# A change to a kernel

A Trainium2 kernel in Tile for eight cores. Each change is traced through the code before it is run; then its result is given, and at the end why.

## The reference

~~~python
import jax, jax.numpy as jnp
from jax import lax
import numpy as np
D_MODEL = 1024
BATCH = 1
SEQ = 512
DEPTH = 1
EPS = 1e-6
SGU_CHUNK = 128
SGU_GROUPS = 8
SGU_WIDTH = D_MODEL
SGU_GROUP_DIM = SGU_WIDTH // SGU_GROUPS
GLA_HEADS = 4
GLA_DK = D_MODEL // 2
GLA_DV = D_MODEL
GLA_HEAD_DK = GLA_DK // GLA_HEADS
GLA_HEAD_DV = GLA_DV // GLA_HEADS
GLA_LOWRANK = 16
GLA_GATE_NORMALIZER = 16.0
GLA_CHUNK = 64
D_FF = -(-(8 * D_MODEL) // (3 * 256)) * 256
IN_SIZES = (SGU_WIDTH, SGU_WIDTH, GLA_DK, GLA_DK, GLA_DV, GLA_DV, GLA_LOWRANK, D_MODEL, D_MODEL)
IN_COLS = 2 * SGU_WIDTH + 2 * GLA_DK + 2 * GLA_DV + GLA_LOWRANK + 2 * D_MODEL
kernel_name = "hybrid_gmlp_gla_gated_merge"
def rms_norm(x, w):
    xf = x.astype(jnp.float32)
    y = xf * lax.rsqrt(jnp.mean(xf * xf, axis=-1, keepdims=True) + EPS)
    return (y * w.astype(jnp.float32)).astype(x.dtype)
def layer_norm(x, w, b):
    xf = x.astype(jnp.float32)
    mu = jnp.mean(xf, axis=-1, keepdims=True)
    var = jnp.mean(jnp.square(xf - mu), axis=-1, keepdims=True)
    y = (xf - mu) * lax.rsqrt(var + EPS)
    return (y * w.astype(jnp.float32) + b.astype(jnp.float32)).astype(x.dtype)
def chunked_sgu(u, v, ln_w, ln_b, w_s, b_s):
    B, S, _ = v.shape
    n = S // SGU_CHUNK
    v = layer_norm(v, ln_w, ln_b)
    vc = v.reshape(B, n, SGU_CHUNK, SGU_GROUPS, SGU_GROUP_DIM)
    mask = jnp.tril(jnp.ones((SGU_CHUNK, SGU_CHUNK), dtype=bool))
    w = jnp.where(mask[None], w_s, jnp.zeros_like(w_s)).astype(v.dtype)
    mixed = jnp.einsum('gts,bnsgc->bntgc', w, vc) + b_s.T.astype(v.dtype)[:, :, None]
    return u * mixed.reshape(B, S, SGU_WIDTH)
def gla(q, k, v, gk, r, norm_w):
    out_dtype = q.dtype
    B, S, _ = q.shape
    n = S // GLA_CHUNK
    def heads(t, d):
        return t.astype(jnp.float32).reshape(B, n, GLA_CHUNK, GLA_HEADS, d).transpose(0, 3, 1, 2, 4)
    qh = heads(q, GLA_HEAD_DK) * (GLA_HEAD_DK ** -0.5)
    kh = heads(k, GLA_HEAD_DK)
    vh = heads(v, GLA_HEAD_DV)
    g = heads(gk, GLA_HEAD_DK)
    b = jnp.cumsum(g, axis=3)
    b_last = b[:, :, :, -1:, :]
    q_dec = qh * jnp.exp(b)
    k_dec = kh * jnp.exp(-b)
    k_end = kh * jnp.exp(b_last - b)
    mask = jnp.tril(jnp.ones((GLA_CHUNK, GLA_CHUNK), dtype=bool))
    scores = jnp.einsum('bhntd,bhnsd->bhnts', q_dec, k_dec)
    scores = jnp.where(mask, scores, 0.0)
    o_intra = jnp.einsum('bhnts,bhnsv->bhntv', scores, vh)
    kv = jnp.einsum('bhnsd,bhnsv->bhndv', k_end, vh)
    decay = jnp.exp(b_last[:, :, :, 0, :])
    def step(state, inp):
        dec, kv_n = inp
        return dec[..., None] * state + kv_n, state
    s0 = jnp.zeros((B, GLA_HEADS, GLA_HEAD_DK, GLA_HEAD_DV), jnp.float32)
    _, s_prev = lax.scan(step, s0, (jnp.moveaxis(decay, 2, 0), jnp.moveaxis(kv, 2, 0)))
    s_prev = jnp.moveaxis(s_prev, 0, 2)
    o = o_intra + jnp.einsum('bhntd,bhndv->bhntv', q_dec, s_prev)
    o = o * lax.rsqrt(jnp.mean(o * o, axis=-1, keepdims=True) + EPS) * norm_w.astype(jnp.float32)
    o = o.transpose(0, 2, 3, 1, 4).reshape(B, S, GLA_DV)
    return (o * jax.nn.silu(r.astype(jnp.float32))).astype(out_dtype)
def setup_float32(seed: int = 0) -> dict:
    key = jax.random.key(0)
    ks = jax.random.split(key, 24)
    L = DEPTH
    nrm = jax.random.normal
    def dense(k, fan_in, fan_out):
        return nrm(k, (L, fan_in, fan_out), jnp.float32) * fan_in ** -0.5
    def gain(k, d):
        return 1.0 + 0.05 * nrm(k, (L, d), jnp.float32)
    return {
        "x": nrm(ks[0], (BATCH, SEQ, D_MODEL), jnp.float32),
        "norm1_w": gain(ks[1], D_MODEL),
        "w_in": dense(ks[2], D_MODEL, IN_COLS),
        "b_in": 0.02 * nrm(ks[3], (L, IN_COLS), jnp.float32),
        "sgu_ln_w": gain(ks[4], SGU_WIDTH),
        "sgu_ln_b": 0.02 * nrm(ks[5], (L, SGU_WIDTH), jnp.float32),
        "sgu_w": 0.5 * SGU_CHUNK ** -0.5 * nrm(ks[6], (L, SGU_GROUPS, SGU_CHUNK, SGU_CHUNK), jnp.float32),
        "sgu_b": 1.0 + 0.1 * nrm(ks[7], (L, SGU_GROUPS, SGU_CHUNK), jnp.float32),
        "w_gk2": dense(ks[8], GLA_LOWRANK, GLA_DK),
        "b_gk": 0.1 * nrm(ks[9], (L, GLA_DK), jnp.float32),
        "gla_norm_w": gain(ks[10], GLA_HEAD_DV),
        "w_branch_a": dense(ks[11], SGU_WIDTH, D_MODEL),
        "w_branch_b": dense(ks[12], GLA_DV, D_MODEL),
        "w_out": dense(ks[13], D_MODEL, D_MODEL),
        "norm2_w": gain(ks[14], D_MODEL),
        "w_ffn_gate": dense(ks[15], D_MODEL, D_FF),
        "w_ffn_up": dense(ks[16], D_MODEL, D_FF),
        "w_ffn_down": dense(ks[17], D_FF, D_MODEL),
        "final_norm_w": 1.0 + 0.05 * nrm(ks[18], (D_MODEL,), jnp.float32),
    }
def reference_float32(x, norm1_w, w_in, b_in, sgu_ln_w, sgu_ln_b, sgu_w, sgu_b, w_gk2, b_gk,
              gla_norm_w, w_branch_a, w_branch_b, w_out, norm2_w, w_ffn_gate, w_ffn_up,
              w_ffn_down, final_norm_w):
    split_points = [int(s) for s in np.cumsum(IN_SIZES)[:-1]]
    h = x
    for l in range(DEPTH):
        xn = rms_norm(h, norm1_w[l])
        proj = xn @ w_in[l] + b_in[l]
        u, v, q, k, vg, r, g_lr, gate_a, gate_b = jnp.split(proj, split_points, axis=-1)
        ya = chunked_sgu(jax.nn.gelu(u), jax.nn.gelu(v), sgu_ln_w[l], sgu_ln_b[l], sgu_w[l], sgu_b[l])
        gk = jax.nn.log_sigmoid((g_lr @ w_gk2[l] + b_gk[l]).astype(jnp.float32)) / GLA_GATE_NORMALIZER
        yb = gla(q, k, vg, gk, r, gla_norm_w[l])
        merged = jax.nn.sigmoid(gate_a) * (ya @ w_branch_a[l]) + jax.nn.sigmoid(gate_b) * (yb @ w_branch_b[l])
        h = h + merged @ w_out[l]
        xn2 = rms_norm(h, norm2_w[l])
        h = h + (jax.nn.silu(xn2 @ w_ffn_gate[l]) * (xn2 @ w_ffn_up[l])) @ w_ffn_down[l]
    return rms_norm(h, final_norm_w)
_drawn_inputs = setup_float32
def setup_float32(seed=0):
    import zlib
    import numpy as np
    out = dict(_drawn_inputs(seed))
    spreads = {}
    factors = {'b_in': 3.514,
     'sgu_ln_w': 8.0,
     'sgu_ln_b': 38.011,
     'b_gk': 4.032,
     'gla_norm_w': 3.379,
     'sgu_b': 2.785,
     'norm2_w': 2.834}
    for name, (base, spread) in spreads.items():
        noise = np.random.default_rng([zlib.crc32(name.encode()), seed]).standard_normal(out[name].shape)
        drawn = base * np.exp(spread * noise) if base else spread * noise
        out[name] = __import__('jax').numpy.asarray(drawn.astype(out[name].dtype))
    for name, factor in factors.items():
        out[name] = (out[name] * factor).astype(out[name].dtype)
    return out
def setup_inputs():
    return {k: jnp.asarray(v).astype(jnp.bfloat16) for k, v in setup_float32(0).items()}
def reference(**inputs):
    out = reference_float32(**{k: v.astype(jnp.float32) for k, v in inputs.items()})
    return jax.tree.map(lambda v: v.astype(jnp.bfloat16), out)
~~~

## The kernel

This version passes the check below. Parts that the changes do not touch are left out, as marked.

~~~python
import concourse.bass as bass
from concourse import mybir
from concourse.replica_groups import get_cc_xor_peer_info
BF = mybir.dt.bfloat16
F32 = mybir.dt.float32
U8 = mybir.dt.uint8
AF = mybir.ActivationFunctionType
ALU = mybir.AluOpType
AX = mybir.AxisListType
ALL = ("core_a", "core_b", "hbm")
EPS = 1e-6
U0, V0, Q0, K0, VG0, R0, GL0, GA0, GB0 = 0, 1024, 2048, 2560, 3072, 4096, 5120, 5136, 6160
def input_shard_spec():
    return {
        "x": (None, ALL, None),
        "sgu_ln_w": (None, ALL),
        "sgu_ln_b": (None, ALL),
        "sgu_w": (None, ALL, None, None),
        "sgu_b": (None, ALL, None),
        "w_gk2": (None, None, ("core_a", "core_b")),
        "b_gk": (None, ("core_a", "core_b")),
        "gla_norm_w": (None, "hbm"),
# ... lines 23 to 31 left out
def kernel(tc, ins, outs):
# ... lines 33 to 41 left out
    ):
        banks = [pp.tile([128, 512], F32, name=f"bank{b}") for b in range(8)]
        turn = [0]
        def ps(shape=(128, 512), dtype=F32, b=None, col=0):
            if b is None:
                b = turn[0] % 8
                turn[0] += 1
            n = 1
            for d in shape[1:]:
                n *= d
            ap = banks[b][0:shape[0], col:col + (n if dtype == F32 else n // 2)]
            if dtype != F32:
                ap = ap.bitcast(dtype)
            return ap if len(shape) == 2 else ap.rearrange("p (a b) -> p a b", a=shape[1])
        def sbt(shape, dtype, name):
            return sb.tile(list(shape), dtype, name=name)
# ... lines 58 to 71 left out
        NS = 35
# ... lines 73 to 75 left out
        ):
            nsem = [0]
            def send(dst, src, sem=None, pat="R p f -> S p R f", **kw):
                if sem is None:
                    sem = cc.sems[nsem[0]]
                    nsem[0] += 1
                return sem, cc.remote_dma_broadcast_einops(dst, src, remote_sem=sem, repeat=pat, **kw)
            def gather(dst, src):
                sem, inc = send(dst, src)
                cc.wait_inc(sem, inc, acquire=[dst])
            def scatter(dst, src):
                sem, inc = send(dst, src.rearrange_multi_partition("(p s) f -> p s f", p=16), None, "R p s f -> S (R p) s f")
                cc.wait_inc(sem, inc, acquire=[dst])
            def gather2(dst, src, acc, part):
                if part[0] is None:
                    part[0] = send(dst, src)
                else:
                    sem, inc = part[0]
                    cc.wait_inc(sem, inc + send(dst, src, sem)[1], acquire=acc)
            def powneg(dst, src, n):
                g.tensor_tensor(dst, src, mhalf[:, 0:n], ALU.pow)
# ... lines 97 to 145 left out
            def win(dst, off, n=128):
                sp.dma_start(dst, w_in[:, bass.ds(off, n)].rearrange("(k p) c -> p k c", p=128))
            win(wv[:, :, 0:128], own + V0)
            win(wkk[:], kqoff)
            def fence(ap):
                sp.keepalive_nop([sp.lower_ap(ap)])
# ... lines 152 to 158 left out
            def late_win():
                fence(xs[3][:])
                win(wvg[:], own + VG0)
                sp.dma_start(wsg[:], ins["sgu_w"][0, 0])
                win(wu[:], own + U0)
                win(wr[:], own + R0)
                for j, n in enumerate(("gla_norm_w", "norm2_w", "sgu_ln_w", "sgu_ln_b")):
                    sp.dma_start(rowC[j:j + 1, :], ins[n][:, :])
            def late_win2():
                fence(kqo[:])
                win(wga[:], own + GA0)
                win(wgb[:], own + GB0)
                sp.dma_start(wb[:], ins["w_branch_b"][0].rearrange("(p k) c -> p k c", p=128))
                sp.dma_start(wa[:], ins["w_branch_a"][0].rearrange("(p k) c -> p k c", p=128))
            wd = sbt([128, 8, 2, 128], BF, "wd")
            wd2 = sbt([128, 6, 128], BF, "wd2")
            wg_ = [sbt([128, 4, 352], BF, f"wg{i}") for i in range(2)]
            wup = [sbt([128, 4, 352], BF, f"wup{i}") for i in range(2)]
            wf = sbt([128, 128], BF, "wf")
            def load_rows(after, dst, src):
                fence(after)
                sp.dma_start(dst, src)
            def load_gate(h_, after):
                load_rows(after, wg_[h_][:], ins["w_ffn_gate"][0].rearrange("(k p) c -> p k c", p=128)[:, 4 * h_:4 * h_ + 4])
            def load_up(h_, after):
                fence(after)
                sp.dma_start(wup[h_][:], ins["w_ffn_up"][0].rearrange("(k p) c -> p k c", p=128)[:, 4 * h_:4 * h_ + 4])
            wdv = ins["w_ffn_down"][0].rearrange("(r f) c -> f r c", r=8)
            def late_loads(after):
                fence(after)
                sp.dma_start(wd[:], wdv[0:256].rearrange("(p j) r c -> p r j c", j=2))
            def late_loads2(after):
                fence(after)
                sp.dma_start(wd2[:].rearrange("p s c -> p (s c)"), wdv[256:352].rearrange("(p s) r c -> r p (s c)", p=16))
                sp.dma_start(wf[:], ins["final_norm_w"].rearrange("(o c) -> o c", o=1).broadcast_to([128, 128]))
            warm = ps()
            def dummy(n, w=512):
                for _ in range(n):
                    pe.matmul(warm[:, 0:w], lhsT=wz[:, 0:128], rhs=wz[:, 0:w], start=True, stop=True)
# ... lines 198 to 228 left out
            def xscale(c):
                dve.tensor_scalar(xn[:, 128 * c:128 * c + 128], xo[:, 128 * c:128 * c + 128], rs[:], None, ALU.mult)
            def xtr(c):
                p = ps((128, 64, 2), BF)
                pe.transpose(p[:].rearrange("p t h -> p (t h)"), xn[:, 128 * c:128 * c + 128], ident)
                return p
            def xsend(c, p):
                dve.tensor_tensor(xs[c][:], p[:], w1T[:].rearrange("p (h c) -> p c h", h=2)[:, c:c + 1, :].broadcast_to([128, 64, 2]), ALU.mult)
                gather(xp[c][:], xs[c][:].rearrange("p t k -> p (t k)"))
# ... lines 238 to 250 left out
            def xtsend():
                xsem = cc.sems[nsem[0]]
                nsem[0] += 1
                cc.wait_inc(xsem, cc.remote_dma_broadcast_einops(xT_all[:], xraw[:], remote_sem=xsem, rearrange="R p S t -> S p R t"), acquire=[xT_all[:]])
            xpt = [xp[c][:].rearrange("p r (t k) -> p k (r t)", k=2) for c in range(4)]
            def X(k, r0, r1):
                return xpt[k % 4][:, k // 4, r0 * 64:r1 * 64]
            def tokmaj(psv, t, w, n, ks):
                for k in ks:
                    pe.matmul(psv, lhsT=X(k, 2 * t, 2 * t + 2), rhs=w[:, k, :n], start=False, stop=(k == 7 and t % 2 == 1))
            def colmaj(pst, w, i, ks=range(8)):
                for k in ks:
                    pe.matmul(pst[:, 0:256], lhsT=w[:, k, :], rhs=X(k, 4 * i, 4 * i + 4), start=(k == 0), stop=(k == 7))
            pv = [ps((128, 2, 144)) for _ in range(2)]
            pk = [ps((128, 256)) for _ in range(2)]
# ... lines 266 to 271 left out
            def vpiece(c):
                for t in range(4):
                    tokmaj(pv[t // 2][:, t % 2, :], t, wv, 144, (c, c + 4))
            def vbias(t):
                pe.matmul(pv[t // 2][:, t % 2, :], lhsT=ones[0:1, :], rhs=vrow[:], start=(t % 2 == 0), stop=False)
            def kpiece(c, i):
                colmaj(pk[i], wkk, i, (c, c + 4))
            def vget(h):
                dve.tensor_copy(gl[:, 2 * h:2 * h + 2, 0:16], pv[h][:, :, 128:144])
                act.activation(vsb[:, 2 * h:2 * h + 2, :], pv[h][:, :, 0:128], AF.Copy)
            def gelv(t):
                act.activation(gv[:, t, :], vsb[:, t, :], AF.Gelu_apprx_tanh, accum_out=st[:, 0, t:t + 1])
            def gsq(t):
                dve.scalar_tensor_tensor(junkD[:, 0:128], gv[:, t, :], 1.0, gv[:, t, :], ALU.mult, ALU.mult, accum_out=st[:, 1, t:t + 1])
            def gsqa(t):
                act.activation(junkA2[:], gv[:, t, :], AF.Square, accum_out=st[:, 1, t:t + 1])
# ... lines 288 to 326 left out
            CU, CR, CGA, CGB, CQ, CK = 0, 4, 5, 6, 7, 8
# ... lines 328 to 334 left out
            def kbev(i):
                dve.tensor_scalar(kqo[:, i * 256:i * 256 + 256], pk[i][:], bco[:, CQ:CQ + 1], None, ALU.add)
            def kqsend():
                sem = cc.sems[nsem[0]]
                nsem[0] += 1
                for arm in tc.SwitchCoreId([mybir.EngineType.Pool], n=128):
                    peer = get_cc_xor_peer_info(arm.logical, 1, node_id_4=arm.node_id_4)
                    dst = kq_all[:, arm.logical % 2, :]
                    cc.remote_dma(dst, kqo[:], remote_sem=sem, pid=peer.peer_pid, routing_id=peer.peer_routing_id, dma_engine_mask=peer.peer_dma_mask)
                    cc.remote_dma(dst, kqo[:], remote_sem=sem, pid=arm.pa.pnc, routing_id=arm.pa.rid, dma_engine_mask=peer.peer_dma_mask)
                cc.wait_inc(sem, 32, acquire=[kq_all[:]])
# ... lines 346 to 355 left out
            def cumsum(h):
                for t in (2 * h, 2 * h + 1):
                    pe.matmul(pct[:, t, :], lhsT=spl[:, t, :], rhs=tri[:], start=True, stop=True)
                    pe.matmul(pcs[:, t, 0:3], lhsT=spl[:, t, :], rhs=cols[:], start=True, stop=True)
# ... lines 360 to 363 left out
            H = (slice(0, 256), slice(256, 512))
# ... lines 365 to 368 left out
            def decay(i):
                dve.tensor_tensor(kdec[:, H[i]], kb[:, H[i]], enb[:, H[i]], ALU.mult)
                dve.tensor_tensor(qdec[:, H[i]], qb[:, H[i]], eb[:, H[i]], ALU.mult)
            pke = [None]
            pvg = [None] * 2
            def vgmm(t):
                if t % 2 == 0:
                    pvg[t // 2] = ps((128, 2, 128), b=4 - t)
                for k in range(8):
                    pe.matmul(pvg[t // 2][:, t % 2, :], lhsT=X(k, 2 * t, 2 * t + 2), rhs=wvg[:, k, :], start=(k == 0), stop=(k == 7))
            def vgev(ts):
                a = ts[0] % 2
                dve.tensor_tensor(vg[:, ts[0]:ts[-1] + 1, :], pvg[ts[0] // 2][:, a:a + len(ts), :], bb[:, 0:128].unsqueeze(1).broadcast_to([128, len(ts), 128]), ALU.add)
            def scmm(i):
                psc = ps((128, 2, 128), b=5 + 2 * i)
                for t2 in range(2):
                    sl = slice((2 * i + t2) * 128, (2 * i + t2) * 128 + 128)
                    pe.matmul(psc[:, t2, :], lhsT=kdec[:, sl], rhs=qdec[:, sl], start=True, stop=True)
                return psc
            def scev(i, psc):
                dve.copy_predicated(sc[:, 2 * i:2 * i + 2, :], mask[:].bitcast(U8).unsqueeze(1).broadcast_to([128, 2, 128]), psc[:])
            def ketr(t):
                pe.transpose(pke[0][:, t, :], kdec[:, t * 128:(t + 1) * 128], ident)
            pU = [None] * 3
            def umm(n):
                pU[n] = ps((128, 128), b=0, col=128 * n)
                pe.matmul(pU[n][:], lhsT=keT[:, n, :], rhs=vg[:, n, :], start=True, stop=True)
            E = lambda n, c: es[:, n, c:c + 1]
# ... lines 397 to 403 left out
            pu = [None] * 2
            def uhalf(i, ks=range(8)):
                if ks[0] == 0:
                    pu[i] = ps((128, 256), b=1 + 2 * i)
                colmaj(pu[i], wu, i, ks)
            def guev(i):
                act.activation(gu[:, H[i]], pu[i][:], AF.Gelu_apprx_tanh, bias=bco[:, CU:CU + 1])
# ... lines 411 to 421 left out
            def omat(i):
                po[i] = ps((128, 256), b=2 + 3 * i)
                for t2 in range(2):
                    t = 2 * i + t2
                    pe.matmul(po[i][:, t2 * 128:t2 * 128 + 128], lhsT=vg[:, t, :], rhs=sc[:, t, :], start=True, stop=(t == 0))
                    if t:
                        pe.matmul(po[i][:, t2 * 128:t2 * 128 + 128], lhsT=sm[:, t - 1, :], rhs=qdec[:, t * 128:t * 128 + 128], start=False, stop=True)
                act.activation(osq[:, H[i]], po[i][:], AF.Square)
            def ssqm(i):
                pss = ps((128, 2), b=6, col=2 * i)
                for t2 in range(2):
                    pe.matmul(pss[:, t2:t2 + 1], lhsT=osq[:, (2 * i + t2) * 128:(2 * i + t2 + 1) * 128], rhs=ones[:, 0:1], start=True, stop=True)
                return pss
            def ssqx(i, pss):
                dve.tensor_copy(ssr[i][:], pss[:])
                gather(ssq_all[i][:], ssr[i][:])
# ... lines 438 to 440 left out
            pr = [None] * 2
            def rhalf(i, ks):
                if ks[0] == 0:
                    pr[i] = ps((128, 256), b=4 - 4 * i)
                colmaj(pr[i], wr, i, ks)
            def rth(i):
                act.activation(thr[:, H[i]], pr[i][:], AF.Tanh, bias=bhalf[:, CR:CR + 1], scale=0.5)
            def rbi(i):
                act.activation(rb[:, H[i]], pr[i][:], AF.Identity, bias=bco[:, CR:CR + 1])
            def srhalf(i):
                dve.scalar_tensor_tensor(sr[:, H[i]], thr[:, H[i]], 1.0, rb[:, H[i]], ALU.add, ALU.mult)
            def ogate(i):
                dve.scalar_tensor_tensor(og[i][:], po[i][:], nwh[:], sr[:, H[i]], ALU.mult, ALU.mult)
            th = {4: sbt([128, 512], BF, "th4"), 5: sbt([128, 512], BF, "th5")}
            def gate(j, w, i):
                c = CGA if j == 4 else CGB
                pg = ps((128, 256), b={(4, 0): 1, (5, 0): 3, (4, 1): 0, (5, 1): 1}[j, i])
                colmaj(pg, w, i)
                act.activation(th[j][:, H[i]], pg[:], AF.Tanh, bias=bhalf[:, c:c + 1], scale=0.5)
# ... lines 460 to 463 left out
            def ybhalf_a(i):
                s1 = sbt([128, 2], F32, f"sp{i}")
                rp = sbt([128, 2], BF, f"rp{i}")
                one = lambda o: ssq_all[i][:, bass.ds(o, 1), :].rearrange("p o f -> p (o f)")
                dve.scalar_tensor_tensor(s1[:], one(hp), 256 * 128 * EPS, one(hp + 1), ALU.add, ALU.add)
                powneg(rp[:], s1[:], 2)
                return rp
            def ybsend(t):
                sl = slice((t % 2) * 128, (t % 2) * 128 + 128)
                scatter(yb_all[t // 2][:, :, sl], yb[t][:])
            def ybmm(i, rp):
                prs = ps((128, 256), b=6 - 2 * i)
                for t2 in range(2):
                    pe.matmul(prs[:, t2 * 128:(t2 + 1) * 128], lhsT=rp[:, t2:t2 + 1].broadcast_to([128, 128]), rhs=ident, start=True, stop=True)
                return prs
            def ybev(i, t2, prs):
                sl = slice(t2 * 128, t2 * 128 + 128)
                dve.tensor_tensor(yb[2 * i + t2][:], prs[:, sl], og[i][:, sl], ALU.mult)
            def lnorm(t):
                dve.tensor_scalar(ln[:, t, :], gv[:, t, :], mu[:, t:t + 1], rv2[:, t:t + 1], ALU.subtract, ALU.mult)
            ya = [sbt([128, 128], BF, f"ya{t}") for t in range(4)]
            yt = [sbt([128, 2, 128], BF, f"yt{i}") for i in range(2)]
            def mixm(i):
                pm = ps((128, 2, 128), b=4 + 3 * i)
                for t2 in range(2):
                    pe.matmul(pm[:, t2, :], lhsT=ln[:, 2 * i + t2, :], rhs=wT[:], start=True, stop=True)
                return pm
            def mixe(i, pm, t2):
                dve.scalar_tensor_tensor(yt[i][:, t2, :], pm[:, t2, :], cln[:], btile[:], ALU.mult, ALU.add)
            def mixg(i, t2):
                t = 2 * i + t2
                dve.tensor_tensor(ya[t][:], yt[i][:, t2, :], gu[:, t * 128:t * 128 + 128], ALU.mult)
            ysem = []
            def yasend(i, t2):
                sl = slice(t2 * 128, t2 * 128 + 128)
                dst, src = ya_all[i][:, :, sl], ya[2 * i + t2][:]
                if i == 0:
                    scatter(dst, src)
                    return
                sem, inc = send(dst, src.rearrange_multi_partition("(p s) f -> p s f", p=16), ysem[0] if ysem else None, "R p s f -> S (R p) s f")
                if t2:
                    cc.wait_inc(sem, ysem[1] + inc, acquire=[ya_all[1][:]])
                ysem[:] = [sem, inc]
            ma = [None, None]
            def abranch(i, t2s=(0, 1)):
                if t2s[0] == 0:
                    ma[i] = sbt([128, 256], BF, f"ma{i}")
                c0, c1 = t2s[0] * 128, t2s[-1] * 128 + 128
                p = ps((128, c1 - c0), b=3 + 4 * i if t2s[0] == 0 else 6)
                for k in range(8):
                    pe.matmul(p[:], lhsT=wa[:, k, :], rhs=ya_all[i][:, k, c0:c1], start=(k == 0), stop=(k == 7))
                dve.scalar_tensor_tensor(ma[i][:, c0:c1], th[4][:, i * 256 + c0:i * 256 + c1], 1.0, p[:], ALU.add, ALU.mult)
            pb = [None] * 4
            def bmm(t):
                i, sl = t // 2, slice((t % 2) * 128, (t % 2) * 128 + 128)
                pb[t] = ps((128, 128), b={0: 2, 1: 0, 3: 0}.get(t))
                for k in range(8):
                    pe.matmul(pb[t][:], lhsT=wb[:, k, :], rhs=yb_all[i][:, k, sl], start=(k == 0), stop=(k == 7))
            def bev(t):
                m = sbt([128, 128], BF, f"mb{t}")
                dve.scalar_tensor_tensor(m[:], th[5][:, t * 128:t * 128 + 128], 1.0, pb[t][:], ALU.add, ALU.mult)
                return m
            def merge(t, m):
                i, sl = t // 2, slice((t % 2) * 128, (t % 2) * 128 + 128)
                mg = sbt([128, 128], BF, f"mg{t}")
                dve.tensor_tensor(mg[:], m[:], ma[i][:, sl], ALU.add)
                scatter(mg_all[i][:, :, sl], mg[:])
                return mg
            vgmm(0)
            cumsum(0)
            cumsum(1)
            act.activation(es[:], pcs[:, :, 0:3], AF.Exp, scale=-1.0 / 16)
            act.activation(enb[:, H[0]], pctf[:, H[0]], AF.Exp, scale=1.0 / 16)
            act.activation(eb[:, H[0]], pctf[:, H[0]], AF.Exp, scale=-1.0 / 16)
            act.activation(enb[:, H[1]], pctf[:, H[1]], AF.Exp, scale=1.0 / 16)
            act.activation(eb[:, H[1]], pctf[:, H[1]], AF.Exp, scale=-1.0 / 16)
            act.activation(dsp[:], one16[:, 0:1], AF.Gelu_apprx_tanh)
            pwt = ps((128, 128), BF, b=3)
            pe.transpose(pwt[:], wsm[:], ident)
            vgmm(1)
            vgmm(2)
            vgmm(3)
            dve.tensor_scalar(ec[:], es[:, 1, 0:2], E(0, 2), None, ALU.mult)
            dve.tensor_copy(wT[:], pwt[:])
            vgev((0, 1))
            decay(0)
            decay(1)
            sc0 = scmm(0)
            pke[0] = ps((128, 3, 128), BF, b=6)
            for t in range(3):
                ketr(t)
            sc1 = scmm(1)
            dve.tensor_copy(keT[:], pke[0][:])
            scev(0, sc0)
            vgev((2, 3))
            scev(1, sc1)
            gelv(0)
            gelv(1)
            uhalf(0)
            umm(0)
            umm(1)
            umm(2)
            act.activation(sm[:, 0, :], pU[0][:], AF.Copy, scale=ec[:, 0:1])
            act.activation(T1[:], pU[1][:], AF.Copy, scale=E(1, 2))
            act.activation(T2[:], pU[2][:], AF.Copy, scale=E(2, 2))
            gelv(2)
            gelv(3)
            gsq(0)
            gsq(1)
            dve.scalar_tensor_tensor(S1[:], pU[0][:], ec[:, 1:2], T1[:], ALU.mult, ALU.add)
            load_rows(S1[:], wo[:], ins["w_out"][0].rearrange("(p k) c -> p k c", p=128))
            gsq(2)
            gsqa(3)
            gather(stat_all[:], st[:].rearrange("p a b -> p (a b)"))
            dve.tensor_scalar(sm[:, 1, :], S1[:], E(2, 0), None, ALU.mult)
            dve.scalar_tensor_tensor(S2[:], S1[:], E(2, 1), T2[:], ALU.mult, ALU.add)
            dve.tensor_scalar(sm[:, 2, :], S2[:], E(3, 0), None, ALU.mult)
            uhalf(1)
            omat(0)
            guev(0)
            rhalf(0, range(0, 8))
            ssqx(0, ssqm(0))
            load_gate(0, ssr[0][:])
            rth(0)
            omat(1)
            rbi(0)
            guev(1)
            dve.tensor_reduce(smm[:], stat_all[:].rearrange("p r s -> p s r"), AX.X, ALU.add)
            dve.tensor_tensor(m2[:], smm[:, 0:4], smm[:, 0:4], ALU.mult)
            dve.tensor_scalar(mu[:], smm[:, 0:4], 1.0 / 1024, None, ALU.mult)
            dve.scalar_tensor_tensor(var[:], m2[:], -1.0 / 1024, smm[:, 4:8], ALU.mult, ALU.add)
            dve.tensor_scalar(rv[:], var[:], 0.0, 1024 * EPS, ALU.max, ALU.add)
            g.tensor_tensor(rv2[:], rv[:], mhalf[:], ALU.pow)
            rhalf(1, range(0, 4))
            ssqx(1, ssqm(1))
            xtsend()
            load_gate(1, ssr[1][:])
            pnc = ps((128, 128), BF, b=7)
            pe.transpose(pnc[:], rowC[:], ident)
            prow = ps((128, 128), b=7, col=64)
            pe.matmul(prow[:], lhsT=ones[:], rhs=wT[:], start=True, stop=True)
            dve.tensor_copy(nco[:], pnc[:, 0:4])
            dve.tensor_scalar(nwh[:], nco[:, 0:1], 8.0, None, ALU.mult)
            dve.tensor_scalar(cln[:], nco[:, 2:3], 32.0, None, ALU.mult)
            btile = sbt([128, 128], F32, "btile")
            dve.scalar_tensor_tensor(btile[:], prow[:], nco[:, CLB:CLB + 1], bb[:, 128:256], ALU.mult, ALU.add)
            r0 = ybhalf_a(0)
            srhalf(0)
            lnorm(0)
            lnorm(1)
            ogate(0)
            rhalf(1, range(4, 8))
            rth(1)
            rbi(1)
            gate(4, wga, 0)
            m0 = mixm(0)
            prs = ybmm(0, r0)
            ybev(0, 0, prs)
            ybsend(0)
            mixe(0, m0, 0)
            ybev(0, 1, prs)
            mixg(0, 0)
            yasend(0, 0)
            ybsend(1)
            mixe(0, m0, 1)
            mixg(0, 1)
            yasend(0, 1)
            r1 = ybhalf_a(1)
            lnorm(2)
            lnorm(3)
            gate(5, wgb, 0)
            gate(4, wga, 1)
            m1 = mixm(1)
            mixe(1, m1, 0)
            mixe(1, m1, 1)
            mixg(1, 0)
            yasend(1, 0)
            mixg(1, 1)
            bmm(0)
            mb0 = bev(0)
            abranch(0, (0,))
            merge(0, mb0)
            yasend(1, 1)
            srhalf(1)
            bmm(1)
            mb1 = bev(1)
            ogate(1)
            abranch(0, (1,))
            merge(1, mb1)
            prs = ybmm(1, r1)
            ybev(1, 0, prs)
            ybsend(2)
            ybev(1, 1, prs)
            dve.tensor_scalar(n2h[:], nco[:, 1:2], 0.5, None, ALU.mult)
            dve.tensor_scalar(xw[:], xT, nco[:, CN2:CN2 + 1], None, ALU.mult)
            gate(5, wgb, 1)
            act.activation(dsp[:], one16[:, 0:1], AF.Silu)
            wf32 = sbt([128, 128], BF, "wf32")
            hT = [sbt([128, 256], BF, f"hT{i}") for i in range(2)]
            hsq = [sbt([128, 256], BF, f"hsq{i}") for i in range(2)]
            hx = [None]
            def wout(t):
                i, sl = t // 2, slice((t % 2) * 128, (t % 2) * 128 + 128)
                phh = ps((128, 128))
                for k in range(8):
                    pe.matmul(phh[:], lhsT=wo[:, k, :], rhs=mg_all[i][:, k, sl], start=(k == 0), stop=(k == 7))
                hw = sbt([128, 128], BF, f"hw{t}")
                tk = slice(t * 128, t * 128 + 128)
                dve.scalar_tensor_tensor(hw[:], phh[:], n2h[:], xw[:, tk], ALU.mult, ALU.add)
                dve.scalar_tensor_tensor(hT[i][:, sl], phh[:], 0.5, xT[:, tk], ALU.mult, ALU.add)
                if i == 0:
                    gather(h_all[i][:, :, sl], hw[:])
                else:
                    gather2(h_all[i][:, :, sl], hw[:], [h_all[i][:]], hx)
                act.activation(hsq[i][:, sl], hT[i][:, sl], AF.Square)
                return hw
            def hsum(i):
                pst = ps((128, 2))
                for t2 in range(2):
                    pe.matmul(pst[:, t2:t2 + 1], lhsT=hsq[i][:, t2 * 128:(t2 + 1) * 128], rhs=ones[:, 0:1], start=True, stop=True)
                hsr = sbt([128, 2], F32, f"hsr{i}")
                dve.tensor_scalar(hsr[:], pst[:], 1.0 / 1024, EPS / 8, ALU.mult, ALU.add)
                gather(hs_all[i][:], hsr[:])
                return hsr
            rh = [sbt([128, 256], F32, f"rh{i}") for i in range(2)]
            hr = [sbt([128, 2], F32, f"hrs{i}") for i in range(2)]
            def hrstd_a(i):
                hsm = sbt([128, 2], F32, f"hsm{i}")
                hrs = hr[i]
                dve.tensor_reduce(hsm[:], hs_all[i][:].rearrange("p r s -> p s r"), AX.X, ALU.add)
                powneg(hrs[:], hsm[:], 2)
                hrb = sbt([128, 2], BF, f"hrb{i}")
                g.tensor_copy(hrb[:], hrs[:])
                return hrb
            def hrstd_b(i, dgs):
                prh = ps((128, 256))
                for t2 in range(2):
                    pe.matmul(prh[:, t2 * 128:(t2 + 1) * 128], lhsT=dgs[:, t2:t2 + 1].broadcast_to([128, 128]), rhs=ident, start=True, stop=True)
                dve.tensor_copy(rh[i][:], prh[:])
            def ffn_mm(i, j, w, sl=slice(0, 256), p=None, ks=range(8)):
                if p is None:
                    p = ps((128, 256))
                for k in ks:
                    pe.matmul(p[:, sl], lhsT=w[k // 4][:, k % 4, j:256:2], rhs=h_all[i][:, k, sl], start=(k == 0), stop=(k == 7))
                return p
            def ftok_mm(i, p=None, ks=range(8), t2s=(0, 1), up=True):
                c, w = (96, wup) if p and up else (0, wg_)
                p = p or [ps((128, 192)) for _ in range(2)]
                for t2 in t2s:
                    for k in ks:
                        pe.matmul(p[t2][:, c:c + 96], lhsT=h_all[i][:, k, t2 * 128:(t2 + 1) * 128], rhs=w[k // 4][:, k % 4, 256:352], start=(k == 0), stop=(k == 7))
                return p
            def ftok_ev(i, p):
                tk = []
                for t2 in range(2):
                    s_ = sbt([128, 96], BF, f"ts{i}{t2}")
                    act.activation(s_[:], p[t2][:, 0:96], AF.Silu, scale=hr[i][:, t2:t2 + 1])
                    a_ = sbt([128, 96], BF, f"ta{i}{t2}")
                    dve.scalar_tensor_tensor(a_[:], p[t2][:, 96:192], hr[i][:, t2:t2 + 1], s_[:], ALU.mult, ALU.mult)
                    tk.append(a_)
                return tk
            def ftok_tr(i, tk):
                pT = ps((96, 256), BF)
                for t2 in range(2):
                    pe.transpose(pT[:, t2 * 128:(t2 + 1) * 128], tk[t2][:], ident)
                ac = sbt([96, 256], BF, f"ac{i}2")
                dve.tensor_copy(ac[:], pT[:])
                acs[i, 2] = ac
                fsend(i, 2, ac[:].rearrange_multi_partition("(p s) f -> p s f", p=16), "R p s f -> S (R p) s f")
            asem = [[], []]
            def fsend(i, j, src, pat="R p f -> S p R f"):
                sem = asem[i][0][0] if asem[i] else None
                asem[i].append(send(act_all[i][j][:], src, sem, pat))
                if len(asem[i]) == 3 - i:
                    cc.wait_inc(asem[i][0][0], sum(n for _, n in asem[i]), acquire=[a[:] for j_, a in enumerate(act_all[i]) if i == 0 or j_ != 1])
            acs = {}
            sgs = {}
            def ffn_gs(i, j, pgt):
                gs = sbt([128, 256], BF, f"gs{i}{j}")
                dve.tensor_tensor(gs[:], pgt[:], rh[i][:], ALU.mult)
                sgs[i, j] = sbt([128, 256], BF, f"sg{i}{j}")
                act.activation(sgs[i, j][:], gs[:], AF.Silu)
            def ffn_last(put):
                us = sbt([128, 256], BF, "usl")
                for t2 in range(2):
                    sl = slice(t2 * 128, t2 * 128 + 128)
                    ac = sbt([128, 128], BF, f"acl{t2}")
                    dve.tensor_tensor(us[:, sl], put[:, sl], rh[1][:, sl], ALU.mult)
                    dve.tensor_tensor(ac[:], us[:, sl], sgs[1, 1][:, sl], ALU.mult)
                    gather(act_all[1][1][:, :, sl], ac[:])
            def ffn_us(i, j, put):
                us = sbt([128, 256], BF, f"us{i}{j}")
                dve.tensor_tensor(us[:], put[:], rh[i][:], ALU.mult)
                ac = sbt([128, 256], BF, f"ac{i}{j}")
                dve.tensor_tensor(ac[:], us[:], sgs[i, j][:], ALU.mult)
                acs[i, j] = ac
                fsend(i, j, ac[:])
            def downmm(pd, t, c0, c1):
                i, sl = t // 2, slice((t % 2) * 128, (t % 2) * 128 + 128)
                pe.matmul(pd, lhsT=hT[i][:, sl], rhs=ident[:, c0:c1], start=True, stop=False)
                for j, n in ((0, 8), (2, 6), (1, 8)):
                    for r in range(n):
                        pe.matmul(pd, lhsT=act_all[i][j][:, r, sl], rhs=wd[:, r, j, c0:c1] if j < 2 else wd2[:, r, c0:c1], start=False, stop=(j == 1 and r == n - 1))
            fss = [sbt([128, 2], F32, f"fss{t}") for t in range(4)]
            for t in range(3):
                g.memset(fss[t][:, 1:2], 0.0)
            def down(t):
                fn = sbt([128, 128], BF, f"fn{t}")
                pd = ps((128, 128))
                downmm(pd[:], t, 0, 128)
                fj = sbt([128, 128], BF, f"fj{t}")
                if t < 2:
                    dve.tensor_tensor(fn[:], pd[:], wf32[:], ALU.mult)
                    act.activation(fj[:], pd[:], AF.Square, accum_out=fss[t][:, 0:1])
                    pr, ac_ = [None], [fin_all[t][:], fss_all[t][:]]
                    gather2(fin_all[t][:], fn[:], ac_, pr)
                    gather2(fss_all[t][:], fss[t][:], ac_, pr)
                else:
                    act.activation(fj[:], pd[:], AF.Square, accum_out=fss[t][:, 0:1])
                    gather(fss_all[t][:], fss[t][:])
                    dve.tensor_tensor(fn[:], pd[:], wf32[:], ALU.mult)
                    gather(fin_all[t][:], fn[:])
            f3 = [None]
            def downhalf(h):
                cs = slice(h * 64, h * 64 + 64)
                pd = ps((128, 64))
                downmm(pd[:], 3, h * 64, h * 64 + 64)
                fj = sbt([128, 64], BF, f"fj3{h}")
                fv = sbt([128, 64], BF, f"fv{h}")
                act.activation(fj[:], pd[:], AF.Square, accum_out=fss[3][:, h:h + 1])
                if h:
                    gather(fss_all[3][:], fss[3][:])
                dve.tensor_tensor(fv[:], pd[:], wf32[:, cs], ALU.mult)
                gather2(fin_all[3][:, :, cs], fv[:], [fin_all[3][:]], f3)
                return fv
            s3 = [sbt([128, 1], F32, f"s3{t}") for t in range(4)]
            fs1 = {}
            rt = [sbt([128, 1], F32, f"rt{t}") for t in range(4)]
            def fsqrt(t):
                act.activation(rt[t][:], fs1[t][:], AF.Sqrt)
            def frec(t):
                dve.reciprocal(s3[t][:], rt[t][:])
            def fpow(t):
                fsqrt(t)
                frec(t)
            def fsum(t):
                s1 = sbt([128, 1], F32, f"s1{t}")
                j8 = sbt([128, 16], F32, f"j8{t}")
                dve.scalar_tensor_tensor(j8[:], fss_all[t][:].rearrange("p r h -> p (r h)"), 64 * EPS, one16[:], ALU.add, ALU.mult, accum_out=s1[:])
                fs1[t] = s1
            fo = {}
            def fscale(t, n):
                o = fo[t] = sbt([128, 8, 128], BF, f"o{t}")
                src = fin_all[t]
                dve.tensor_scalar(o[:, 0:n, :], src[:, 0:n, :], s3[t][:], None, ALU.mult)
                if n < 8:
                    act.activation(o[:, n:8, :], src[:, n:8, :], AF.Copy, scale=s3[t][:])
            def fstore(t):
                sp.dma_start(out[0, t * 128:(t + 1) * 128, :], fo[t][:].rearrange("p r c -> p (r c)"))
            def fhalf(t, h, on_act, q):
                o = sbt([128, 4, 128], BF, f"o{t}{h}")
                src = fin_all[t][:, 4 * h:4 * h + 4, :]
                if on_act:
                    act.activation(o[:], src, AF.Copy, scale=s3[t][:])
                else:
                    dve.tensor_scalar(o[:], src, s3[t][:], None, ALU.mult)
                q.dma_start(out[0, t * 128:t * 128 + 128, h * 512:h * 512 + 512], o[:].rearrange("p r c -> p (r c)"))
            turn[0] = 3
            wout(0)
            ybsend(3)
            abranch(1)
            hw1 = wout(1)
            dgh = [None, None]
            hsr0 = hsum(0)
            bmm(2)
            merge(2, bev(2))
            load_up(0, hsr0[:])
            a0 = ffn_mm(0, 0, wg_, slice(0, 128))
            turn[0] += 1
            tp = ftok_mm(0, t2s=(0,))
            bmm(3)
            dgh[0] = hrstd_a(0)
            mgt3 = merge(3, bev(3))
            load_up(1, mgt3[:])
            late_loads(mgt3[:])
            ffn_mm(0, 0, wg_, slice(128, 256), a0)
            ftok_mm(0, tp, t2s=(1,), up=False)
            hrstd_b(0, dgh[0])
            ffn_gs(0, 0, a0)
            a1 = ffn_mm(0, 1, wg_)
            wout(2)
            hw3 = wout(3)
            late_loads2(hw3[:])
            tp = ftok_mm(0, tp, range(0, 4))[:2]
            b0 = ffn_mm(0, 0, wup, ks=range(0, 4))
            tp = ftok_mm(0, tp, range(4, 8))
            tk = ftok_ev(0, tp)
            ffn_gs(0, 1, a1)
            ffn_mm(0, 0, wup, p=b0, ks=range(4, 8))
            hsum(1)
            ffn_us(0, 0, b0)
            b1 = ffn_mm(0, 1, wup)
            ftok_tr(0, tk)
            ffn_us(0, 1, b1)
            dgh[1] = hrstd_a(1)
            a0 = ffn_mm(1, 0, wg_)
            tp = ftok_mm(1)
            tp = ftok_mm(1, tp)
            hrstd_b(1, dgh[1])
            tk = ftok_ev(1, tp)
            b0 = ffn_mm(1, 0, wup)
            ffn_gs(1, 0, a0)
            ftok_tr(1, tk)
            ffn_us(1, 0, b0)
            a1 = ffn_mm(1, 1, wg_)
            ffn_gs(1, 1, a1)
            act.activation(dsp[:], one16[:, 0:1], AF.Sqrt)
            dve.tensor_scalar(wf32[:], wf[:], 32.0, None, ALU.mult)
            down(0)
            b1 = ffn_mm(1, 1, wup)
            ffn_last(b1)
            fsum(0)
            fpow(0)
            down(1)
            fscale(0, 8)
            fstore(0)
            down(2)
            fsum(1)
            fpow(1)
            downhalf(0)
            fsum(2)
            fscale(1, 8)
            downhalf(1)
            fence(fss[3][:])
            fstore(1)
            fsqrt(2)
            frec(2)
            fscale(2, 8)
            fstore(2)
            fsum(3)
            fsqrt(3)
            seen = sbt([128, 1], BF, "seen")
            dve.tensor_copy(seen[:], fin_all[3][:, 0, 0:1])
            frec(3)
            fhalf(3, 0, False, sp)
            fhalf(3, 1, False, sp)
~~~

## The check

Each version is built for the chip and then run in the instruction-level simulator with its race detector on. The run must end, and the outputs must be finite and agree with the reference within bounds. A version can fail by a data race, a semaphore race, a deadlock, NaN or inf, wrong values, a read of memory that it has not written, or a refusal by the build. The simulator fills memory that was never written with NaN and refuses most reads of bytes that still belong to an earlier tile. Tile gives a tile its slot at its first write; tiles of one tag take their slots in the order in which the code first writes them, while other ready work may be reordered; a deadlock over slots is found when the kernel is built.

## Change 1, to the kernel above

~~~diff
--- before.py
+++ after.py
@@ -677,8 +677,8 @@
                     gather2(h_all[i][:, :, sl], hw[:], [h_all[i][:]], hx)
                 act.activation(hsq[i][:, sl], hT[i][:, sl], AF.Square)
                 return hw
-            def hsum(i):
-                pst = ps((128, 2))
+            def hsum(i, b=None):
+                pst = ps((128, 2), b=b)
                 for t2 in range(2):
                     pe.matmul(pst[:, t2:t2 + 1], lhsT=hsq[i][:, t2 * 128:(t2 + 1) * 128], rhs=ones[:, 0:1], start=True, stop=True)
                 hsr = sbt([128, 2], F32, f"hsr{i}")
@@ -692,8 +692,9 @@
                 hrs = hr[i]
                 dve.tensor_reduce(hsm[:], hs_all[i][:].rearrange("p r s -> p s r"), AX.X, ALU.add)
                 powneg(hrs[:], hsm[:], 2)
+            def hrstd_c(i):
                 hrb = sbt([128, 2], BF, f"hrb{i}")
-                g.tensor_copy(hrb[:], hrs[:])
+                dve.tensor_copy(hrb[:], hr[i][:])
                 return hrb
             def hrstd_b(i, dgs):
                 prh = ps((128, 256))
@@ -834,38 +835,42 @@
             abranch(1)
             hw1 = wout(1)
             dgh = [None, None]
-            hsr0 = hsum(0)
             bmm(2)
             merge(2, bev(2))
+            a0 = ffn_mm(0, 0, wg_, slice(0, 128))
+            hsr0 = hsum(0)
             load_up(0, hsr0[:])
-            a0 = ffn_mm(0, 0, wg_, slice(0, 128))
             turn[0] += 1
             tp = ftok_mm(0, t2s=(0,))
             bmm(3)
-            dgh[0] = hrstd_a(0)
+            hrstd_a(0)
             mgt3 = merge(3, bev(3))
             load_up(1, mgt3[:])
             late_loads(mgt3[:])
+            dgh[0] = hrstd_c(0)
             ffn_mm(0, 0, wg_, slice(128, 256), a0)
             ftok_mm(0, tp, t2s=(1,), up=False)
+            a1 = ffn_mm(0, 1, wg_)
             hrstd_b(0, dgh[0])
             ffn_gs(0, 0, a0)
-            a1 = ffn_mm(0, 1, wg_)
             wout(2)
             hw3 = wout(3)
             late_loads2(hw3[:])
             tp = ftok_mm(0, tp, range(0, 4))[:2]
             b0 = ffn_mm(0, 0, wup, ks=range(0, 4))
+            b1 = ffn_mm(0, 1, wup, ks=range(0, 4))
+            turn[0] += 1
+            hsum(1, 3)
             tp = ftok_mm(0, tp, range(4, 8))
             tk = ftok_ev(0, tp)
             ffn_gs(0, 1, a1)
             ffn_mm(0, 0, wup, p=b0, ks=range(4, 8))
-            hsum(1)
             ffn_us(0, 0, b0)
-            b1 = ffn_mm(0, 1, wup)
+            ffn_mm(0, 1, wup, p=b1, ks=range(4, 8))
             ftok_tr(0, tk)
             ffn_us(0, 1, b1)
-            dgh[1] = hrstd_a(1)
+            hrstd_a(1)
+            dgh[1] = hrstd_c(1)
             a0 = ffn_mm(1, 0, wg_)
             tp = ftok_mm(1)
             tp = ftok_mm(1, tp)
~~~

### Trace

1. The diff, in order.
 - `hsum` takes `b` and passes it to `ps((128, 2), b=b)`: the PSUM bank of `pst`.
 - `hrstd_a` loses the bf16 cast. `hrstd_c(i)` makes `hrb` with `dve.tensor_copy(hrb[:], hr[i][:])`, formerly on `g`.
 - `hsum(0)` moves behind `merge(2, ...)` and the first half of `a0`; `load_up(0, hsr0[:])` follows it.
 - `hrstd_a(0)` now returns nothing; `hrstd_c(0)` runs after `late_loads`.
 - `a1 = ffn_mm(0, 1, wg_)` moves in front of `hrstd_b(0, ...)`.
 - `b1` is split into k 0..3 and k 4..7, its first half early. `turn[0] += 1` and `hsum(1, 3)` follow that half.
 - `hrstd_a(1)` and `hrstd_c(1)` are called in turn.

2. The cast. `hr[i]` is an SBUF fp32 `[128, 2]` tile written by `powneg(hrs[:], hsm[:], 2)`, since `hrs = hr[i]`. `hrstd_c` reads the same tile under that name and returns a `[128, 2]` BF tile. VectorE may read and write SBUF in these dtypes. The GpSimd to VectorE dependency goes through a tile, so it is ordered by Tile. Both `hrstd_c` calls stand after their `hrstd_a` and before their `hrstd_b`. Names `hrb0` and `hrb1` are each made once. Nothing is left over here.

3. Semaphores. `hsum(0)` calls `gather`, which takes the next `cc.sems[nsem[0]]`. Its place moves behind `merge(2)`'s scatter, so the two exchange numbers. Every core traces the same sequence, and the number of sends is unchanged, so `NS = 35` is as sufficient as before. `hsum(1)` also gathers once, now before the `fsend` calls of half 0, again one exchange of indices. No semaphore is newly shared.

4. The fence of `load_up(0, hsr0[:])`. `hsr0` is written by `hsum(0)` just above. `wup[0]` is first read by `ftok_mm(0, tp, range(0, 4))`, which stands after the load. `late_loads` still follows it on `sp`. `hsum(0)` needs only `hsq[0]`, written by `wout(0)` and `wout(1)`, so the fence cannot wait on something behind itself.

5. Banks, counted by hand from `turn[0] = 3` in the new order.
 - `wout(0)`: bank 3, turn 4. `abranch(1)`: fixed `3 + 4 * 1` = 7. `wout(1)`: bank 4, turn 5.
 - `bmm(2)`: `.get(2)` is None, so bank 5, turn 6.
 - `a0`: bank 6, turn 7. `hsum(0)`: bank 7, turn 8. `turn[0] += 1`: 9.
 - `ftok_mm(0, t2s=(0,))`: banks 1 and 2, turn 11. `bmm(3)`: fixed 0.
 - The second half of `a0` and the second `ftok_mm` call get `p`, so they take no bank.
 - `a1`: 11 % 8 = 3, turn 12. `hrstd_b(0)`: bank 4, turn 13.
 - `wout(2)`: bank 5, turn 14. `wout(3)`: bank 6, turn 15. `b0`: bank 7, turn 16. `b1`: bank 0, turn 17.
 - `turn[0] += 1`: 18. `hsum(1, 3)`: bank 3. `ftok_tr(0)`: bank 2, turn 19. The next `a0`: bank 3, turn 20.

6. Does each reuse come after the last read? Bank 7 for `hsum(0)`: `abranch(1)` has been consumed into `ma[1]`. Bank 3 for `a1`: `wout(0)`'s `phh` has been read by its two VectorE ops. Bank 4 for `prh`: `wout(1)`'s `phh` likewise. Bank 5: `bev(2)` has read `pb[2]`. Bank 6 for `wout(3)`: `ffn_gs(0, 0, a0)` stands earlier. Bank 7 for `b0`: `hsr0` has been computed. Bank 0 for `b1`: `bev(3)` has read `pb[3]`. Bank 2 for `ftok_tr(0)`: `ftok_ev(0, tp)` stands earlier. These close.

7. Does bank 3 for `hsum(1, 3)` also come after the last read of its holder? The holder is `a1`, `banks[3][0:128, 0:256]`. Its only consumer is `ffn_gs(0, 1, a1)`, which reads all of `pgt[:]`. In the new order `hsum(1, 3)` is called before `tp = ftok_mm(0, tp, range(4, 8))`, `ftok_ev(0, tp)` and then `ffn_gs(0, 1, a1)`. So the read is still to come.

8. Do the bytes overlap? `ps((128, 2), b=3)` has `col=0`, giving `banks[3][0:128, 0:2]`. The two matmuls of `hsum(1)` write columns 0 and 1 with `start=True`, all 128 partitions. By the Trainium skill's page on PSUM, such a matmul overwrites the elements it names and clears only bits elsewhere in the bank, so columns 2..255 of `a1` keep their data. Columns 0 and 1 now hold sums of squares.

9. Could dependency tracking save it? `banks[b]` are single tiles made once, so no slot change keeps the old data. The code's order is write `a1`, write `pst`, read `pst` (`hsr1`), read `a1`. Tile orders overlapping accesses in that order, so there is no race: the read of `a1` faithfully gets the overwritten columns. Could the bank count be off by one? With `hrstd_b(0)` before `a1`, as in the passing code, bank 3 would hold `prh`, already copied to `rh[0]`. The diff puts `a1` in front, so the two banks change places: `a1` in 3, `prh` in 4.

10. How large is the damage? Column c of `a1` is token c of half 0, partitions being FFN columns. Columns 0 and 1 become `hsq[1]` sums over 128 features, of token p of half 1, on the order of a hundred or more and always positive. `ffn_gs` multiplies by `rh[0]` and applies Silu, which is near identity there. The gate for tokens 0 and 1 is then around a hundred instead of a few units, over 128 FFN columns on every core. `ffn_us(0, 1, b1)` sends it to all cores, and `down(0)` sums it into output rows 0 and 1, which become essentially unrelated to the reference. The numbers stay finite.

11. Remaining places. `b1`'s halves: `start=(k == 0)` in the first, `stop=(k == 7)` in the second, bank 0 untouched between, so the sum is sound. `b0` in bank 7 and `tp` in banks 1 and 2 are open across `hsum(1, 3)`, but it clears bits only in bank 3. `tp`'s gate columns 0:96 are complete before the up group starts in 96:192. `a0`'s two column ranges are complete groups in sequence.

12. Weighing. One fault is found, certain on every schedule: `hsum(1, 3)` overwrites columns 0 and 1 of `a1` before `ffn_gs(0, 1, a1)` reads them. It is ordered, finite, built of legal operands and waits for nothing new. The forecast is wrong values in the first two token rows.

Verdict before the run: it gives wrong values (chance of passing: 4 in 100).

### Result

The version gave wrong values.

~~~text
AssertionError: relative error 7.636036e-02 > 2e-2
assert 0.0763603564888356 < 0.02
~~~

## Trying a fix

Steps 7 to 9 found this fault: `hsum(1, 3)` overwrites two columns of unread `a1`, consistent with the relative error 7.636036e-02 against 2e-2. The repair needs a bank already read out; bank 4 held `prh`, copied to `rh[0]`, and keeps the new order.

~~~diff
--- before.py
+++ after.py
@@ -861,5 +861,5 @@
             b1 = ffn_mm(0, 1, wup, ks=range(0, 4))
             turn[0] += 1
-            hsum(1, 3)
+            hsum(1, 4)
             tp = ftok_mm(0, tp, range(4, 8))
             tk = ftok_ev(0, tp)
~~~

Bank 4's `prh` is consumed by `dve.tensor_copy(rh[i][:], prh[:])` before `hsum(1, 4)`, and `ftok_mm(1)` takes banks 4 and 5 only after `hsr1` is computed. The turn count is unchanged: `ftok_tr(0)` takes bank 2 and the next `a0` bank 3, after `ffn_gs(0, 1, a1)`. The open sums sit in banks 7, 0, 1 and 2. The remaining risk is a smaller fault hidden behind the wrong values, which the count does not show. Chance of passing: 94 in 100.

The patched version passed the check.

The run confirms that with `hsum(1, 4)` the outputs agree with the reference within bounds; the patched version was not run on a chip. The patch cures the fault: bank 4's `prh` is read before `pst` is written there. It keeps every move of the change. A bank already read out is one repair and not the only one: the sums of `a1` are complete by then, so columns of bank 3 from 256 on would have left its data whole too. The printed code shows no other place that needs mending. The moves passed together, so none is proven alone.

## Why change 1 failed

The rule is in the code: `banks[b]` is one tile handed out under several names, and Tile orders overlapping accesses as they are written without keeping an older value for a later reader. Before the change `hsum(1)` drew bank 0 from the counter, after `bev(3)` had read it, and stood behind `ffn_gs(0, 1, a1)`. A chip would compute the same wrong rows.

The trace in hindsight. Steps 5, 7 and 8 decided it: recounting gives `a1` in bank 3, `pst` in columns 0:2, and the read still to come. Step 10's forecast of two ruined rows fits the size of the error if that is a ratio of norms: two unrelated rows of 512 would give about sqrt(2·2/512) = 0.088. A per-row error was not printed.

Step 3 is false in "again one exchange of indices": between the new and old places of `hsum(1)` stand `ftok_mm`, `ftok_ev`, `ffn_gs` and `ffn_mm`, none of which sends, and the old call already preceded `ffn_us(0, 0, b0)`. Its semaphore index is unchanged.

Step 4 is false in "needs only `hsq[0]`": the matmuls also read `ones[:, 0:1]`, which is used earlier too. Step 10 is loose in "of token p of half 1": that holds for column 0, while column 1 holds the sum of token 128 + p. The conclusion is the same.

The pass of the patched version shows that the cast, the split of `b1` and the earlier `a1` are sound together under the check. No second fault showed.

To carry over. When a change pins a PSUM bank by number and also reorders calls that draw banks from a rotating counter, recount the counter in the new order. Then check that the columns which the pinned call writes have had their last read in code order, and that a matmul with `start=True` there meets no open accumulation in the same bank and quadrants.
